# A change to a kernel

A Trainium2 kernel in raw Bass. Each change is traced through the code before it is run; then its result is given, and at the end why.

## The inputs

From the reference program:

~~~python
D_MODEL = 1024
BATCH = 1
SEQ = 512
DEPTH = 2
GRID_W = 64
CTX_LEN = 256
D_MIX = D_MODEL
GROUP_W = D_MIX // 4
HEAD_DIM = 64
NA_HEADS = GROUP_W // HEAD_DIM
NA_WIN_ROWS = 8
NA_WIN_COLS = 16
CONV_CH = GROUP_W
CONV_K = 31
GQA_Q_HEADS = GROUP_W // HEAD_DIM
GQA_KV_HEADS = GQA_Q_HEADS // 2
DIFF_HEADS = 4
DIFF_QK_DIM = GROUP_W // (2 * DIFF_HEADS)
DIFF_V_DIM = 2 * DIFF_QK_DIM
N_EXPERTS = 16
D_EXPERT = D_MODEL
EC_CAPACITY_FACTOR = 2
Q_BLOCK = 128
ROPE_BASE = 10000.0
EPS = 1e-6
IN_SPLITS = (
    NA_HEADS * HEAD_DIM, NA_HEADS * HEAD_DIM, NA_HEADS * HEAD_DIM,
    2 * CONV_CH,
    GQA_Q_HEADS * HEAD_DIM, GQA_KV_HEADS * HEAD_DIM, GQA_KV_HEADS * HEAD_DIM,
    2 * DIFF_HEADS * DIFF_QK_DIM, 2 * DIFF_HEADS * DIFF_QK_DIM, DIFF_HEADS * DIFF_V_DIM,
)
D_IN = sum(IN_SPLITS)
IN_OFFSETS = tuple(int(v) for v in np.cumsum(IN_SPLITS)[:-1])
kernel_name = "hybrid_parallel_group_diffusion_block"
~~~

The reference program's inputs, by name, type and shape:

~~~text
x: float32 [1, 512, 1024]
c: float32 [1, 1024]
ctx: float32 [1, 256, 1024]
c_ctx: float32 [1024]
norm1_g: float32 [2, 1024]
w_mod: float32 [2, 1024, 6144]
b_mod: float32 [2, 6144]
w_in: float32 [2, 1024, 2560]
na_rpb: float32 [2, 4, 15, 31]
conv_dw_w: float32 [2, 31, 256]
conv_dw_b: float32 [2, 256]
conv_ln_g: float32 [2, 256]
conv_ln_b: float32 [2, 256]
conv_pw_w: float32 [2, 256, 256]
conv_pw_b: float32 [2, 256]
gqa_qn_g: float32 [2, 64]
gqa_kn_g: float32 [2, 64]
diff_lq1: float32 [2, 32]
diff_lk1: float32 [2, 32]
diff_lq2: float32 [2, 32]
diff_lk2: float32 [2, 32]
diff_norm_g: float32 [2, 64]
w_out: float32 [2, 1024, 1024]
norm2_g: float32 [2, 1024]
w_router: float32 [2, 1024, 16]
w_gate: float32 [2, 16, 1024, 1024]
w_up: float32 [2, 16, 1024, 1024]
w_down: float32 [2, 16, 1024, 1024]
final_g: float32 [1024]
~~~

## The kernel

This version passes the check below. Parts that the changes do not touch are left out, as marked.

~~~python
from contextlib import ExitStack
import math
import numpy as np
# ... lines 4 to 9 stand in the diff
P = 128
D = 1024
KD = D // P
LAT, CTX = 512, 256
TOK = LAT + CTX
TL, TC = LAT // P, CTX // P
LAYERS = 2
GRID_W, ROWS = 64, LAT // 64
# ... lines 18 to 20 left out
HD = 64
DQ = 32
E = 16
CAP_L, CAP_C = 2 * LAT // E, 2 * CTX // E
# ... lines 25 to 30 left out
PAIRS = E // 2
LAM_INIT = [0.8 - 0.6 * math.exp(-0.3 * l) for l in range(LAYERS)]
NEG = -1.0e30
SMALL = {}
_at = 0
for _name, _n in (("router", KD * E), ("b_mod", 96), ("norm1", 16), ("norm2", 16), ("taps", 2 * TAPS), ("dw_b", 2), ("ln_g", 2),
                  ("ln_b", 2), ("pw_b", 2), ("qn", 1), ("kn", 1), ("dn", 1), ("lam", 4 * DQ),
                  ("final", KD)):
    SMALL[_name] = (_at, _at + _n)
    _at += _n
SMALL_N = _at
# ... lines 42 to 48 stand in the diff
QK_AT = 0
V_AT = QK_AT + 11 * TOK
WORK_AT = V_AT + 6 * 640
ZW = TOK + 4 * HALO
ACCW = ZW - 2 * HALO
# ... lines 54 to 58 left out
TA_AT = TAB_AT + 4 * LAT
TB_AT = TA_AT + TOK
BIAS_DR = 14
BT_AT = WORK_AT
EX_AT = BT_AT + 4 * BIAS_DR * GRID_W
PT_AT = EX_AT + 3 * TOK
# ... lines 65 to 70 stand in the diff
YL_AT = 13056
# ... lines 72 to 88 stand in the diff
    ctx = ExitStack()
    with ctx:
        def sb(name, shape):
            return ctx.enter_context(nc.sbuf_tensor(name, shape, F32))
        ring = sb("ring", [P, RING, KD, BLK])
        h = sb("h", [P, KD, TOK])
        u = sb("u", [P, KD, TOK])
        arena = sb("arena", [P, ARENA])
        small = sb("small", [P, LAYERS, SMALL_N])
        const = sb("const", [P, CONST_N])
        cond = sb("cond", [P, KD, 2])
        cond_t = sb("cond_t", [P, KD, 2])
        cond_w = sb("cond_w", [P, KD, 32])
        mod = sb("mod", [P, LAYERS, 48, 2])
        gain = sb("gain", [P, 2, KD, 2])
        lam = sb("lam", [P, 4])
        qn_s = sb("qn_s", [P, 2])
# ... lines 106 to 115 stand in the diff
            if len(shape) == 2:
                v = v.rearrange("p (a b) -> p a b", b=shape[1])
            if len(shape) == 3:
                v = v.rearrange("p (a b c) -> p a b c", b=shape[1], c=shape[2])
            return v
        def sm(l, name):
            lo, hi = SMALL[name]
            return small[:, l, lo:hi]
        def cst(name, parts=P):
            lo, hi = CONST[name]
            return const[0:parts, lo:hi]
        psf = ps[:, :, :].rearrange("p b n -> p (b n)")
# ... lines 128 to 136 left out
        hn_tmp = [tmp[0], tmp[1], view(ACC_AT, TOK)]
        rope_tmp = [view(ACC_AT + TOK + i * LAT, LAT) for i in range(2)]
        bt = view(BT_AT, 4, BIAS_DR * GRID_W)
        ex = view(EX_AT, 3, TOK)
        pt = view(PT_AT, TOK)
        qst = view(QST_AT, 16, P)
# ... lines 143 to 160 stand in the diff
        used = [ctx.enter_context(nc.semaphore(f"used{s}")) for s in range(RING)]
        names = ("loaded x_loaded stored cond_tanh cond_done mod_mm mod_cp mod_pk mod_ev self0 gain_done lam_dot lam_exp fin_mm fin_sq "
                 "fin_root fin_rinv fin_out").split()
        sig = {n: ctx.enter_context(nc.semaphore(n)) for n in names}
        SINCE = {}
# ... lines 166 to 179 stand in the diff
                "t_dve": (12, 12), "t_act": (12, 0), "o_mm": (12, 12), "o_ev": (12, 12), "y_mm": (2, 2), "y_ev": (2, 2),
                "self": (24, 20)}
        at_sem = {n: ctx.enter_context(nc.semaphore("at_" + n)) for n in ATTN}
        def attn_since(l, kind):
            done = (0, 0) if (l, kind) == (0, "lat") else (TL, 0) if kind == "ctx" else (TL, TC)
            return {n: done[0] * x + done[1] * y for n, (x, y) in ATTN.items()}
        for l in range(LAYERS):
            for n in per_layer:
                sig[n, l] = ctx.enter_context(nc.semaphore(f"{n}_{l}"))
        def parts_of(l, second=False):
            both = [(0, LAT, 0), (LAT, CTX, 1)]
# ... lines 191 to 206 left out
        T_TILES = [("nq", 0, 0, 0), ("nq", 0, 1, 1), ("k", 0, 2, 2), ("k", 0, 3, 3),
# ... lines 208 to 252 left out
        AHEAD = 3
# ... lines 254 to 292 left out
        def _(pe):
# ... lines 294 to 342 left out
            for l in range(LAYERS):
# ... lines 344 to 349 left out
                nt = nv = 0
                pc = parts_of(0)[:2 - l]
                now = None
                for step in P_STEPS:
# ... lines 354 to 361 left out
                    elif what == "t":
                        kind, _, ct, _ = T_TILES[step[1]]
# ... lines 364 to 460 left out
                for kind in kinds(l):
# ... lines 462 to 474 left out
                    def tile(it, first=False, last=False):
# ... lines 476 to 490 left out
                        for i in range(12):
# ... lines 492 to 495 left out
                            src = ex[:, last_score[i] % AHEAD, :]
# ... lines 497 to 541 left out
                if l == 0:
                    pe.wait_ge(sig["mod_ev"], MOD_C + RING * TC)
# ... lines 544 to 548 left out
                pe.wait_ge(sig["c_y", l], since("c_y", l) + 1)
# ... lines 550 to 575 left out
                nt = TL + (TC if l == 0 else 0)
# ... lines 577 to 584 left out
                mm.then_inc(sig["r_grp", l], 1)
                pe.wait_ge(sig["r_cpy", l], since("r_cpy", l) + 1)
# ... lines 587 to 591 left out
                for x in range(2 * nt):
                    if x == UT_FIRST:
                        pe.wait_ge(sig["r_aff", l], since("r_aff", l) + 1)
                        for t in range(nt):
                            mm = pe.transpose(ps[0:E, t // 4, P * (t % 4):P * (t % 4) + P], lg[:, t, :], cst("ident"))
                        mm.then_inc(sig["r_tr", l], 1)
                    if x >= 2:
                        pe.wait_ge(sig["ut_ev", l], since("ut_ev", l) + x - 1)
                    for y in range(4):
# ... lines 601 to 630 stand in the diff
                def block_products(i, bank, cols, stationary, w):
                    for k in range(KD):
                        for c in range(2):
                            if i < 2:
                                mm = pe.matmul(ps[64 * c:64 * c + 64, bank, cols:cols + 256], stationary(k, i),
# ... lines 636 to 639 left out
                                mm = pe.matmul(ps[g:g + 32, bank, cols:cols + 256], stationary(k, 2 + e),
                                               w[e][:, k, 256 * c:256 * c + 256], start=k == 0, stop=k == KD - 1,
                                               tile_position=(0, g))
                        if k == 1:
# ... lines 644 to 660 stand in the diff
                        def transpose_h(i):
                            pe.wait_ge(sig["e_h", l], pp * (2 * NI) + NI * half_p + i + 1)
                            for q in range(4):
                                mm = pe.transpose(ps[:, 2 * i, P * q:P * q + P], h_tok[i][:, P * q:P * q + P], cst("ident"))
                            mm.then_inc(sig["e_ht"], 1)
                        for x in range(4):
                            half, gu = x // 2, x % 2
                            w = []
                            for e in range(2):
# ... lines 670 to 672 left out
                                mm.then_inc(sig["e_gu", l], 1)
# ... lines 674 to 677 left out
                            if both:
                                if x == 0:
                                    pe.wait_ge(sig["e_acc", l], pp * 16 + half_p * 8)
# ... lines 681 to 684 left out
                        for dh in range(2):
                            w = []
                            for i in range(NI):
# ... lines 688 to 692 left out
                                mm.then_inc(sig["e_dn", l], 1)
                                dn += 1
                                count = pp * (2 * DN) + DN * half_p + dn
                                if i == 2:
                                    held = [(n0 + 8 + 2 * dh + e, sig["e_dn", l], count) for e in range(2)]
                                elif not both:
                                    held = [(n, sig["e_dn", l], count)]
                                if dn == 1:
# ... lines 701 to 713 stand in the diff
                                pe.matmul(ps[:, 4 + dt % 2, 0:CTX], yc[:, P * dt:P * dt + P], s_ctx, start=True, stop=True)
                            pe.matmul(ps[:, 6 + dt % 2, :], yl[:, P * dt:P * dt + P], s_lat, start=True,
                                      stop=True).then_inc(sig["e_sc", l], 1)
            for k in range(KD):
                pe.wait_ge(sig["fin_sq"], k + 1)
                pe.matmul(ps[:, 0, :], cst("ones_d"), ex[:, k % 2, 0:LAT], start=k == 0,
                          stop=k == KD - 1).then_inc(sig["fin_mm"], 1)
        @block.scalar
        def _(act):
            act.wait_ge(sig["loaded"], 48)
            act.activation(cond_t[:], cond[:], ACT.Tanh, scale=0.5).then_inc(sig["cond_tanh"], 1)
            def norm(which, l, parts):
                for k in range(KD):
# ... lines 727 to 730 left out
                    elif l:
                        act.wait_ge(sig["e_acc", l - 1], 8 * (PAIRS - 1) + k + 1)
# ... lines 733 to 735 left out
                act.activation(ex[:, 2, 0:t1], bank2(0, t1), ACT.Sqrt, bias=cst("eps")).then_inc(sig[which + "_root", l], 1)
# ... lines 737 to 742 left out
            for l in range(LAYERS):
# ... lines 744 to 749 left out
                nt = nv = 0
                pc = parts_of(0)[:2 - l]
                wc = pc[-1][0] + pc[-1][1]
                for step in P_STEPS:
                    what = step[0]
                    if what == "t":
                        kind, _, _, dst = T_TILES[step[1]]
                        wd = t_width(l, kind)
                        src = bank2(2 * (nt % 2), wd)
                        act.wait_ge(sig["t_mm", l], since("t_mm", l) + nt + 1)
# ... lines 760 to 763 left out
                        else:
                            scale = {"nq": HD ** -0.5, "dq": DQ ** -0.5}.get(kind, 1.0)
# ... lines 766 to 768 left out
                    elif what == "v":
                        _, _, cn, v0 = V_COLS[step[1]]
                        act.wait_ge(sig["v_mm", l], since("v_mm", l) + nv + 1)
                        act.activation(val[:, step[2], v0:v0 + cn], ps[:, 4 + nv % 2, 0:cn],
                                       ACT.Copy).then_inc(sig["v_ev", l], 1)
# ... lines 774 to 781 left out
                    elif what == "c_var":
                        act.wait_ge(sig["c_var", l], since("c_var", l) + 1)
                        act.activation(tmp[2][:, 0:wc], bank2(6, wc), ACT.Sqrt,
                                       bias=cst("eps")).then_inc(sig["c_root", l], 1)
# ... lines 786 to 797 left out
                    elif what == "hn_sq":
                        i = step[1]
                        wd = t_width(l, HN[i][1])
                        act.activation(hn_tmp[i][:, 0:wd], qk[:, HN[i][0], 0:wd], ACT.Square).then_inc(sig["hn_sq", l], 1)
                    elif what == "hn":
                        i = step[1]
                        wd = t_width(l, HN[i][1])
                        act.wait_ge(sig["hn_mm", l], since("hn_mm", l) + i + 1)
                        act.activation(hn_tmp[i][:, 0:wd], bank2(HN_BANK[i], wd), ACT.Sqrt,
                                       bias=cst("eps")).then_inc(sig["hn_root", l], 1)
                act.wait_ge(sig["v_mm", l], since("v_mm", l) + nv)
                act.activation(u[:, 2:4, 0:wc], conv_y[:, :, 0:wc], ACT.Copy).then_inc(sig["c_y", l], 1)
                for kind in kinds(l):
                    s, s0 = at_sem, attn_since(l, kind)
                    lat = kind == "lat"
                    k0, kn, trips = (0, TOK, TL) if lat else (LAT, CTX, TC)
                    def outputs(it):
                        base = it * P + k0
                        act.wait_ge(s["y_mm"], it * 2 + (s0["y_mm"] + 1))
                        act.activation(u[:, 4:8, bass.ds(base, P)], ps[:, 2, :].rearrange("p (a b) -> p a b", b=P),
                                       ACT.Copy).then_inc(s["y_ev"], 1)
                        act.wait_ge(s["y_mm"], it * 2 + (s0["y_mm"] + 2))
                        act.activation(u[:, 0:2, bass.ds(base, P)],
                                       ps[:, 3 if lat else 5, 0:CTX].rearrange("p (a b) -> p a b", b=P),
                                       ACT.Copy).then_inc(s["y_ev"], 1)
                    def tile(it, first=False, last=False):
                        def exp(j, ahead=0):
                            act.wait_ge(s["s_max"], it * 16 + (16 * ahead + s0["s_max"] + nth(j)))
                            src = ex[:, j % AHEAD, 0:kn] if (lat and j >= NA0) else bank2(2 * (j % AHEAD), kn)
                            act.activation(ex[:, j % AHEAD, 0:kn], src, ACT.Exp, bias=negmax[:, j:j + 1],
                                           accum_out=sums[:, j:j + 1]).then_inc(s["s_exp"], 1)
                        if first:
                            for j in EARLY.values():
                                exp(j)
                        else:
                            outputs(it - 1)
                        late = []
                        for i in range(12):
                            if lat:
                                act.wait_ge(s["t_mm"], it * 24 + (s0["t_mm"] + 2 * i + 2))
                                act.activation(pt[:, LAT:TOK], ps[:, 7, 0:CTX], ACT.Copy).then_inc(s["t_act"], 1)
                            for j in late:
                                exp(j)
                            new = new_scores(i)
                            early = 0 if i + 1 in DIFF else 1
                            for j in new[:early]:
                                exp(j)
                            if i in EARLY and not last:
                                exp(EARLY[i], 1)
                            late = new[early:]
                        assert not late
# ... lines 849 to 858 left out
                for i in range(2):
                    act.wait_ge(sig["dn_mm", l], since("dn_mm", l) + i + 1)
                    act.activation(ex[:, i, 0:wc], bank2(2 * i, wc), ACT.Sqrt, bias=cst("eps")).then_inc(sig["dn_root", l], 1)
                act.wait_ge(sig["dn_done", l], since("dn_done", l) + 2)
                norm("n2", l, parts_of(l, True))
                nt = TL + (TC if l == 0 else 0)
                act.wait_ge(sig["r_cp", l], since("r_cp", l) + 1)
                act.activation(lg[:, 0:nt, :], lg[:, 0:nt, :], ACT.Exp).then_inc(sig["r_exp", l], 1)
# ... lines 867 to 883 stand in the diff
                take_gather(0, 0)
                with act.Fori(0, PAIRS // 2) as pp:
                    for half_p in range(2):
                        def tanh(i):
                            if i < 2:
                                act.wait_ge(sig["e_gu", l], pp * 16 + 8 * half_p + 5 + i)
                            else:
                                act.wait_ge(sig["e_cgu"], pp * 8 + 4 * half_p + 3)
                            act.activation(h_tok[i], ps[:, 2 * i, :], ACT.Tanh, scale=0.5).then_inc(sig["e_tanh", l], 1)
                        def h_transposed(i):
                            act.wait_ge(sig["e_ht"], pp * (2 * NI) + (l * 3 * PAIRS + NI * half_p + i + 1))
                            for c in range(2):
                                dst = he[i].rearrange("p (b c q) t -> p b c q t", b=2, c=2)[:, :, c, :, :]
                                src = ps[:, 2 * i, :].rearrange("p (b q c t) -> p b q c t", b=2, q=2, c=2)[:, :, :, c, :]
                                last = act.activation(dst, src, ACT.Copy)
                            last.then_inc(sig["e_hev"], 1)
                        def take_y(dh, i):
                            act.wait_ge(sig["e_dn", l], pp * (2 * DN) + DN * half_p + (DN // 2) * dh + i + 1)
                            act.wait_ge(sig["e_sc", l], pp * 16 + 8 * half_p)
# ... lines 903 to 907 left out
                            last.then_inc(sig["e_y", l], 1)
                        for i in range(NI):
                            if i == 2:
                                h_transposed(0)
                            tanh(i)
                        if not both:
                            h_transposed(0)
# ... lines 915 to 926 stand in the diff
                    act.wait_ge(sig["fin_mm"], k - 1)
                act.activation(ex[:, k % 2, 0:LAT], h[:, k, 0:LAT], ACT.Square).then_inc(sig["fin_sq"], 1)
            act.wait_ge(sig["fin_mm"], KD)
            act.activation(ex[:, 2, 0:LAT], ps[:, 0, :], ACT.Sqrt, bias=cst("eps")).then_inc(sig["fin_root"], 1)
        @block.vector
        def _(dve):
            selfs = {}
            def link(ins, key):
                selfs[key] = selfs.get(key, 0) + 1
                ins.then_inc(sig[key], 1)
                dve.wait_ge(sig[key], selfs[key])
            dve.wait_ge(sig["loaded"], 48)
            for l in range(LAYERS):
                lv = sm(l, "lam").rearrange("p (a b) -> p a b", b=DQ)
                for i in range(2):
                    dve.tensor_tensor_reduce(ex[:, i, 0:DQ], lv[:, 2 * i, :], lv[:, 2 * i + 1, :], 1.0, 0.0, ALU.mult,
                                             ALU.add, lam[:, 2 * l + i:2 * l + i + 1]).then_inc(sig["lam_dot"], 1)
# ... lines 944 to 947 left out
            dve.tensor_copy(cond_w[:, :, :].rearrange("p k (r c) -> p k r c", c=2),
                            cond[:].unsqueeze(2).to_broadcast([P, KD, 16, 2])).then_inc(sig["cond_done"], 1)
# ... lines 950 to 958 left out
            def mod_add(m, bank, l, j):
                dve.wait_ge(sig["mod_pk"], m + 1)
                dve.tensor_tensor(mod[:, l, bass.ds(j * 4, 4), :].rearrange("p (c x) d -> p x c d", x=2),
                                  ps[:, bank, 256:264].rearrange("p (x c d) -> p x c d", x=2, c=2),
                                  bm[:, l, bass.ds(j * 4, 4), :].rearrange("p (c x) d -> p x c d", x=2),
                                  ALU.add).then_inc(sig["mod_ev"], 1)
# ... lines 965 to 968 left out
            def make_gain(l, i):
                g = sm(l, ("norm1", "norm2")[i]).rearrange("p (k c) -> p k c", c=2)
                dve.scalar_tensor_tensor(gain[:, i, :, :], mod[:, l, 24 * i + 8:24 * i + 16, :], 1.0, g, ALU.add,
                                         ALU.mult).then_inc(sig["gain_done"], 1)
# ... lines 973 to 976 left out
            def norm(which, l, parts, inverted=False):
                dve.wait_ge(sig[which + "_root", l], since(which + "_root", l) + 1)
                i = 0 if which == "n1" else 1
                for t0, n, c in parts:
                    if not inverted:
                        invert(l, (t0, n, c))
                    for k in range(KD):
                        dve.scalar_tensor_tensor(u[:, k, t0:t0 + n], h[:, k, t0:t0 + n], gain[:, i, k, c:c + 1],
                                                 ex[:, 2, t0:t0 + n], ALU.mult, ALU.mult).then_inc(sig[which + "_pre", l], 1)
            for l in range(LAYERS):
                me = ("self", l)
# ... lines 988 to 1062 left out
                    dve.tensor_tensor(t, ps[:, 2 * (i % 2), :], tab[:, tb + 1, :], ALU.mult).then_inc(sig["rp_done", l], 1)
                    link(dve.tensor_tensor(qk[:, tile, 0:LAT], qk[:, tile, 0:LAT], tab[:, tb, :], ALU.mult), me)
                    dve.wait_ge(sig["rp_done", l], since("rp_done", l) + i + 1)
                    dve.tensor_tensor(qk[:, tile, 0:LAT], qk[:, tile, 0:LAT], t, ALU.add).then_inc(sig["rp_add", l], 1)
# ... lines 1067 to 1080 left out
                for kind in kinds(l):
# ... lines 1082 to 1085 left out
                    def tile(it, first=False, last=False):
                        cnt = [0]
# ... lines 1088 to 1091 left out
                        def top(j, ahead=0):
# ... lines 1093 to 1096 left out
                            if lat and j >= NA0:
                                off = (6 * GRID_W) - it * (2 * GRID_W)
# ... lines 1099 to 1101 left out
                                src = ex[:, j % AHEAD, 0:kn]
                            else:
                                src = bank2(b, kn)
# ... lines 1105 to 1118 left out
                        for i in range(12):
# ... lines 1120 to 1139 left out
                            dve.tensor_scalar(otok[:, HD * hd:HD * hd + HD], ps[:, 7, o0:o0 + HD], rsum[:, j:j + 1], None,
                                              ALU.mult).then_inc(s["o_ev"], 1)
# ... lines 1142 to 1157 left out
                for i in range(2):
                    dve.wait_ge(sig["dn_root", l], since("dn_root", l) + i + 1)
                    link(dve.reciprocal(ex[:, i, 0:wc], ex[:, i, 0:wc]), me)
                    dve.scalar_tensor_tensor(u[:, 6 + i, 0:wc], u[:, 6 + i, 0:wc], qn_s[:, 1:2], ex[:, i, 0:wc], ALU.mult,
                                             ALU.mult).then_inc(sig["dn_done", l], 1)
# ... lines 1163 to 1176 left out
                nt = TL + (TC if l == 0 else 0)
                dve.wait_ge(sig["r_grp", l], since("r_grp", l) + 1)
                dve.tensor_copy(rt[0:16 * nt, :], ps[0:16 * nt, 2, 0:256]).then_inc(sig["r_cpy", l], 1)
# ... lines 1180 to 1186 left out
                dve.tensor_tensor(lgv, lgv, mx6[:, 0:nt].unsqueeze(2).to_broadcast([P, nt, E]),
                                  ALU.subtract).then_inc(sig["r_cp", l], 1)
                dve.wait_ge(sig["r_exp", l], since("r_exp", l) + 1)
                link(dve.tensor_reduce(mx6[:, 0:nt], lgv, AX.X, ALU.add), me)
                link(dve.reciprocal(mx6[:, 0:nt], mx6[:, 0:nt]), me)
# ... lines 1192 to 1240 stand in the diff
                                                     ALU.mult).then_inc(sig["tap", l], 1)
                            dve.wait_ge(sig["tap", l], pp * (2 * NI) + (2 * TAPS + NI * half_p + i + 1))
                            if i < 2:
                                dve.wait_ge(sig["e_gu", l], pp * 16 + 8 * half_p + 7 + i)
                            else:
                                dve.wait_ge(sig["e_cgu"], pp * 8 + 4 * half_p + 4)
                            dve.tensor_tensor(h_tok[i], h_tok[i], ps[:, 2 * i + 1, :], ALU.mult).then_inc(sig["e_h", l], 1)
                        for dt in range(KD):
                            dve.wait_ge(sig["e_sc", l], pp * 16 + 8 * half_p + dt + 1)
# ... lines 1250 to 1254 left out
                            last.then_inc(sig["e_acc", l], 1)
                dve.wait_ge(sig["e_acc", l], 8 * PAIRS)
# ... lines 1257 to 1259 left out
            for k in range(KD):
                dve.scalar_tensor_tensor(u[:, k, 0:LAT], h[:, k, 0:LAT], sm(0, "final")[:, k:k + 1], ex[:, 2, 0:LAT], ALU.mult,
                                         ALU.mult).then_inc(sig["fin_out"], 1)
        @block.gpsimd
        def _(pool):
            for l in range(LAYERS):
                pool.wait_ge(sig["n1_pre", l], since("n1_pre", l) + 2 * KD)
                pool.memset(z[:, :, :], 0.0).then_inc(sig["z_zero", l], 1)
                pool.dma_start(tab[:, :, :], a["tables"]).then_inc(sig["tables", l], 16)
                pool.dma_start(pw[:], a["pw"][l]).then_inc(sig["layer_in", l], 16)
                pool.wait_ge(sig["c_y", l], since("c_y", l) + 1)
                pool.dma_start(bt[:, :, :], a["rpb"][l]).then_inc(sig["bias_ld", l], 16)
                pool.wait_ge(sig["rp_add", l], since("rp_add", l) + 7)
                pool.memset(qst[:, 0:4, :], 0.0).then_inc(sig["q_zero", l], 1)
                pool.wait_ge(sig["q_zero", l], since("q_zero", l) + 1)
                for kind in kinds(l):
                    s, s0 = at_sem, attn_since(l, kind)
                    k0, trips = (0, TL) if kind == "lat" else (LAT, TC)
                    if kind == "ctx":
                        pool.wait_ge(at_sem["s_mm"], 16 * TL)
                    def stage(g, t0, before):
                        for x, (pn, src, dst, tiles, units) in enumerate(STAGE[g]):
                            pool.tensor_copy(qst[dst:dst + pn, units, :],
                                             qk[src:src + pn, tiles, bass.ds(t0, P)]).then_inc(s["q_st"], 1)
# ... lines 1284 to 1290 left out
                    if kind == "lat":
                        pool.wait_ge(sig["bias_ld", l], since("bias_ld", l) + 16)
                        btv = bt[:, :, :].rearrange("p h (m w) -> p (h m) w", w=GRID_W)
                        pool.tensor_tensor(btv, btv, cst("mask").unsqueeze(1).to_broadcast([P, 4 * BIAS_DR, GRID_W]),
                                           ALU.add).then_inc(sig["bias_done", l], 1)
                    with pool.Fori(1, trips) as it:
                        for g in range(3):
                            pool.wait_ge(s["s_mm"], it * 16 + (s0["s_mm"] - 16 + (NA0 if g < 2 else 16)))
                            stage(g, it * P + k0, it * 10 + s0["q_st"])
# ... lines 1300 to 1322 stand in the diff
        lo, hi = CONST[name]
        c[:, lo:hi] = v
    p = np.arange(P)
    put("ident", np.eye(P))
    put("ones_d", 1.0 / D)
    put("ones_c", 1.0 / 256)
    put("ones_h", (p[:, None] // HD == p[None, :] // HD) / HD)
    put("swap32", p[:, None] == (p[None, :] ^ 32))
    put("swap16", p[:, None] == (p[None, :] ^ 16))
    j = p % GRID_W
# ... lines 1333 to 1341 stand in the diff
    t = np.arange(LAT)
    rows, cols = (t // GRID_W).astype(np.float32), (t % GRID_W).astype(np.float32)
    for i, d in enumerate((HD, DQ)):
        half, nf = d // 2, d // 4
        inv = (1.0 / (np.float32(10000.0) ** (np.arange(nf, dtype=np.float32) / np.float32(nf)))).astype(np.float32)
# ... lines 1347 to 1351 left out
def kernel(x, c, ctx, c_ctx, norm1_g, w_mod, b_mod, w_in, na_rpb, conv_dw_w, conv_dw_b, conv_ln_g, conv_ln_b,
# ... lines 1353 to 1356 left out
    L = LAYERS
# ... lines 1358 to 1366 left out
    cmat, tables = constants()
    small = np.zeros((P, L, SMALL_N), np.float32)
    def put(name, v):
        lo, hi = SMALL[name]
        small[:, :, lo:hi] = np.moveaxis(np.asarray(v).reshape(L, P, -1), 0, 1)
# ... lines 1372 to 1381 left out
    put("qn", np.tile(np.asarray(gqa_qn_g), (1, 2)))
    put("kn", np.tile(np.asarray(gqa_kn_g), (1, 2)))
    put("dn", np.tile(np.asarray(diff_norm_g), (1, 2)))
# ... lines 1385 to 1394 left out
    rpb = np.zeros((L, 4, 15, 2 * GRID_W - 1), np.float32)
    rpb[..., GRID_W - WIN_C:GRID_W - WIN_C + 2 * WIN_C - 1] = np.asarray(na_rpb)
    j, w = np.arange(GRID_W)[:, None], np.arange(GRID_W)[None, :]
    rpb = rpb[..., w - j + GRID_W - 1]
    rpb = np.stack([rpb[:, :, 1 - r:1 - r + BIAS_DR] for r in range(2)], 1)
    rpb = np.ascontiguousarray(rpb.transpose(0, 1, 4, 2, 3, 5)).reshape(L, P, 4, BIAS_DR * GRID_W)
# ... lines 1401 to 1407 stand in the diff
    nc = bacc.Bacc("TRN2", target_bir_lowering=False, num_devices=1)
    args = {n: nc.dram_tensor("in_" + n, v.shape, F32, kind="ExternalInput").ap() for n, v in arrays.items()}
    out = nc.dram_tensor("out_t", (P, KD, LAT), F32, kind="ExternalOutput").ap()
    program(nc, args, out)
# ... lines 1412 to 1414 left out
~~~

## The check

Each version is built for the chip and then run in the instruction-level simulator with its race detector on. The run must end, and the outputs must be finite and agree with the reference within bounds. A version can fail by a data race, a semaphore race, a deadlock, NaN or inf, wrong values, a read of memory that it has not written, or a refusal by the build. The simulator fills memory that was never written with NaN and refuses most reads of bytes that still belong to an earlier tile.

## Change 1, to the kernel above

~~~diff
--- before.py
+++ after.py
@@ -4,6 +4,8 @@
 import concourse.bass as bass
 from concourse import mybir
 F32 = mybir.dt.float32
+I32 = mybir.dt.int32
+U32 = mybir.dt.uint32
 ALU = mybir.AluOpType
 ACT = mybir.ActivationFunctionType
 AX = mybir.AxisListType
@@ -42,7 +44,7 @@
 CONST = {}
 _at = 0
 for _name, _n in (("ident", P), ("ones_d", P), ("ones_c", P), ("ones_h", P), ("swap32", P), ("swap16", P),
-                  ("mask", GRID_W), ("iota", 64), ("j_lat", 1), ("j_ctx", 1), ("eps", 1), ("pick", 4)):
+                  ("mask", GRID_W), ("eps", 1), ("pick", 4)):
     CONST[_name] = (_at, _at + _n)
     _at += _n
 CONST_N = _at
@@ -65,6 +67,8 @@
 QST_AT = PT_AT + TOK
 OT_AT = QST_AT + 16 * P
 UTOK_AT = 0
+XT_AT = 0
+XC_AT = XT_AT + D
 XE_AT = UTOK_AT + 6 * D
 HE_AT = XE_AT + 2 * KD * 192
 HTOK_AT = HE_AT + 3 * KD * 64
@@ -72,17 +76,16 @@
 YC_AT = YL_AT + D
 SL_AT = YC_AT + D
 SC_AT = SL_AT + LAT
-GL_AT = SC_AT + CTX
-GC_AT = GL_AT + TL * P
-PBL_AT = GC_AT + TC * 64
-PBC_AT = PBL_AT + 2 * LAT
-PTOK_AT = PBC_AT + 2 * CTX
-LG_AT = PTOK_AT + 6 * (E + 2)
-AFFT_AT = LG_AT + 6 * E
-WRK_AT = AFFT_AT + TOK
-CUM_AT = WRK_AT + TOK
-POS_AT = CUM_AT + TOK
-ARENA = max(OT_AT + 6 * P, TB_AT + TOK, POS_AT + TOK)
+IOTA_AT = SC_AT + CTX
+LG_AT = IOTA_AT + LAT
+WRK_AT = LG_AT + 6 * E
+VAL_AT = WRK_AT + LAT
+IDX_AT = VAL_AT + 64
+RK_AT = IDX_AT + 64
+SLOT_AT = RK_AT + 4 * P
+RT_AT = SLOT_AT + 64
+TK = 48
+ARENA = max(OT_AT + 6 * P, TB_AT + TOK, RT_AT + 256)
 assert EX_AT <= ACC_AT
 assert HTOK_AT + 3 * 512 <= YL_AT
 def program(nc, a, out):
@@ -106,10 +109,12 @@
         negmax = sb("negmax", [P, 16])
         sums = sb("sums", [P, 16])
         rsum = sb("rsum", [P, 16])
-        top8 = sb("top8", [E, 8])
+        rows_l = ctx.enter_context(nc.sbuf_tensor("rows_l", [P, PAIRS], I32))
+        rows_c = ctx.enter_context(nc.sbuf_tensor("rows_c", [64, PAIRS], I32))
+        ranks = ctx.enter_context(nc.sbuf_tensor("ranks", [TK, 64], U32))
         mx6 = sb("mx6", [P, 12])
         ps = ctx.enter_context(nc.psum_tensor("ps", [P, 8, 512], F32))
-        route = nc.dram_tensor("route", [E, 2, TOK], F32, kind="Internal").ap()
+        u_rows = nc.dram_tensor("u_rows", [TOK, D], F32, kind="Internal").ap()
         def view(at, *shape, parts=P):
             n = int(np.prod(shape))
             v = arena[0:parts, at:at + n]
@@ -143,18 +148,19 @@
         pw = view(PW_AT, 2, 256)
         otok = view(OT_AT, TOK)
         utok = view(UTOK_AT, 6, D)
-        gl, gc = view(GL_AT, TL, P), view(GC_AT, TC, 64)
+        xt, xc = view(XT_AT, D), view(XC_AT, D)
         s_lat, s_ctx = view(SL_AT, LAT), view(SC_AT, CTX)
         yl, yc = view(YL_AT, D), view(YC_AT, D)
-        pbl, pbc = view(PBL_AT, 2, LAT), view(PBC_AT, 2, CTX)
-        ptok = view(PTOK_AT, 6, E + 2)
-        rt = view(CUM_AT, 256)
+        iota = view(IOTA_AT, LAT)
+        rk = view(RK_AT, 4, P, parts=TK)
+        wrk, top = view(WRK_AT, LAT, parts=TK), view(VAL_AT, 64, parts=TK)
+        slot_l, gate_l = view(SLOT_AT, PAIRS), view(SLOT_AT + 8, PAIRS)
+        slot_c, gate_c = view(SLOT_AT + 16, PAIRS // 2), view(SLOT_AT + 24, PAIRS // 2)
+        rt = view(RT_AT, 256)
         MOD_TOK = {"start": [view(EX_AT + i * 256, 256) for i in range(2)], "in": [view(TA_AT, 256), view(TB_AT, 256)],
                    "context": [view(PT_AT + (1 + i) * CTX, CTX) for i in range(2)],
                    "out": [view(PT_AT + i * 256, 256) for i in range(2)]}
         lg = view(LG_AT, 6, E)
-        afft, wrk = view(AFFT_AT, TOK, parts=E), view(WRK_AT, TOK, parts=E)
-        cum, pos = view(CUM_AT, TOK, parts=E), view(POS_AT, TOK, parts=E)
         he = [view(HE_AT + i * KD * 64, KD, 64) for i in range(3)]
         h_tok = [view(HTOK_AT + i * 512, 512) for i in range(3)]
         filled = [ctx.enter_context(nc.semaphore(f"filled{s}")) for s in range(RING)]
@@ -166,14 +172,14 @@
         for names_, n_ in (("n1_sq n1_mm n2_sq n2_mm o_mm o_ev", 8), ("n1_pre n1_u n2_pre n2_u", 16), ("t_mm t_ev", 15),
                            ("v_mm v_ev", 18), ("q_zero z_done c_sq c_lin c_tanh c_pw c_out dn_sq dn_mm dn_root dn_done", 2),
                            ("n1_root n2_root z_zero c_mean c_cent c_var c_root c_act bias_done r_mm r_cp r_exp r_aff r_tr "
-                            "r_afft r_pos r_ptr c_y r_grp r_cpy", 1), ("tables layer_in", 16), ("hn_sq hn_mm hn_root hn_done", 3),
-                           ("rp_mm rp_done rp_add", 7), ("bias_ld", 16), ("r_store", 32), ("ut_mm ut_ev", 12)):
+                            "r_afft r_rank r_ptr r_rows r_slot c_y r_grp r_cpy", 1), ("tables layer_in", 16), ("hn_sq hn_mm hn_root hn_done", 3),
+                           ("rp_mm rp_done rp_add", 7), ("bias_ld", 16), ("iota_ld", 16), ("ut_mm ut_ev", 12)):
             for n in names_.split():
                 SINCE[n] = n_
                 sig[n, 0] = sig[n, 1] = ctx.enter_context(nc.semaphore(n))
         def since(n, l):
             return l * SINCE[n]
-        per_layer = "tap e_clear e_bc e_s e_g e_xmm e_xev e_gu e_tanh e_h e_dn e_y e_sc e_acc self".split()
+        per_layer = "tap e_clear u_st e_s e_g e_xmm e_xev e_gu e_tanh e_h e_dn e_y e_sc e_acc self".split()
         for n in ("e_ht", "e_hev", "e_cgu"):
             sig[n] = ctx.enter_context(nc.semaphore(n))
         ATTN = {"q_st": (10, 10), "s_mm": (16, 16), "s_max": (16, 16), "s_exp": (16, 16), "p_diff": (4, 4), "t_mm": (24, 12),
@@ -601,30 +607,26 @@
                         mm = pe.transpose(ps[:, 4 + x % 2, P * y:P * y + P],
                                           u[:, 4 * (x % 2) + y, P * (x // 2):P * (x // 2) + P], cst("ident"))
                     mm.then_inc(sig["ut_mm", l], 1)
-                pe.wait_ge(sig["r_pos", l], since("r_pos", l) + 1)
-                for t in range(nt):
-                    mm = pe.transpose(ps[:, 3, E * t:E * t + E], pos[:, P * t:P * t + P], cst("ident", E)[:, 0:E])
-                mm.then_inc(sig["r_ptr", l], 1)
                 both = l == 0
                 XW = 192 if both else P
+                tk = TK if both else E
+                pe.wait_ge(sig["r_rank", l], since("r_rank", l) + 1)
+                for x in range(4 if both else 2):
+                    mm = pe.transpose(ps[:, 3, tk * x:tk * x + tk], rk[0:tk, x, :], cst("ident", tk)[:, 0:tk])
+                mm.then_inc(sig["r_ptr", l], 1)
                 pe.wait_ge(sig["ut_ev", l], since("ut_ev", l) + 2 * nt)
                 pe.wait_ge(sig["mod_ev"], 2 * MOD_BLOCKS)
                 xe = [view(XE_AT + i * KD * 192, KD, XW) for i in range(2)]
-                def gather(buf, cnt, dts=range(KD)):
-                    pe.wait_ge(sig["e_g", l], cnt + 1)
-                    for dt in dts:
-                        pe.wait_ge(sig["e_xev", l], cnt * 8 + max(dt - 1, 0))
-                        b = 6 + dt % 2
-                        if both:
-                            lo = ps[:, b, 0:XW].rearrange("p (x y) -> p x y", y=64)[:, 0:3:2, :]
-                        else:
-                            lo = ps[:, b, 0:XW]
-                        for t in range(TL):
-                            mm = pe.matmul(lo, utok[:, t, P * dt:P * dt + P], gl[:, t, :], start=t == 0, stop=t == TL - 1)
-                        if both:
-                            for t in range(TC):
-                                mm = pe.matmul(ps[:, b, 64:128], utok[:, TL + t, P * dt:P * dt + P], gc[:, t, :],
-                                               start=t == 0, stop=t == TC - 1)
+                def gather(buf, cnt, groups=range(4)):
+                    pe.wait_ge(sig["e_g", l], (cnt + 1) * (32 if both else 16))
+                    for g in groups:
+                        pe.wait_ge(sig["e_xev", l], cnt * 4 + max(g - 1, 0))
+                        for y in range(2):
+                            d0 = P * (2 * g + y)
+                            mm = pe.transpose(ps[:, 6 + g % 2, XW * y:XW * y + P], xt[:, d0:d0 + P], cst("ident"))
+                            if both:
+                                mm = pe.transpose(ps[:, 6 + g % 2, XW * y + P:XW * y + 192], xc[0:64, d0:d0 + P],
+                                                  cst("ident", 64)[:, 0:64])
                         mm.then_inc(sig["e_xmm", l], 1)
                 NI = 3 if both else 2
                 DN = 3 * 2 if both else 2 * 2
@@ -644,17 +646,17 @@
                             while held:
                                 release(held.pop(0))
                     return mm
-                pe.wait_ge(sig["e_clear", l], 1)
                 gather(0, 0)
+                pe.wait_ge(sig["r_slot", l], since("r_slot", l) + 1)
                 with pe.Fori(0, PAIRS // 2) as pp:
                     for half_p in range(2):
                         buf = half_p
-                        pe.wait_ge(sig["e_xev", l], pp * 16 + (half_p + 1) * 8)
+                        pe.wait_ge(sig["e_xev", l], pp * 8 + (half_p + 1) * 4)
                         n0 = at["exp", l] + 12 * half_p
                         held = []
                         ht0 = pp * (2 * NI) + (l * 3 * PAIRS + NI * half_p)
                         def tokens(k, i):
-                            x0 = (0, 128, 64, 96)[i] if both else 64 * i
+                            x0 = (0, 64, 128, 160)[i]
                             return xe[buf][:, k, x0:x0 + (64 if i < 2 else 32)]
                         def hidden(k, i):
                             return he[i][:, k, :] if i < 2 else he[2][:, k, 32 * (i - 2):32 * (i - 2) + 32]
@@ -701,13 +703,13 @@
                                     for ii in range(1, NI):
                                         transpose_h(ii)
                                     pe.wait_ge(sig["e_acc", l], (pp * 2 + half_p) * 8)
-                                    gather(1 - buf, pp * 2 + half_p + 1, range(4))
-                        gather(1 - buf, pp * 2 + half_p + 1, range(4, KD))
+                                    gather(1 - buf, pp * 2 + half_p + 1, range(2))
+                        gather(1 - buf, pp * 2 + half_p + 1, range(2, 4))
                         while held:
                             release(held.pop(0))
                         pe.wait_ge(sig["e_s", l], pp * 2 + half_p + 1)
                         pe.wait_ge(sig["e_y", l], pp * (2 * DN) + DN * half_p + DN)
-                        pe.wait_ge(sig["e_xev", l], (pp * 2 + half_p + 2) * 8)
+                        pe.wait_ge(sig["e_xev", l], (pp * 2 + half_p + 2) * 4)
                         for dt in range(KD):
                             pe.wait_ge(sig["e_acc", l], pp * 16 + half_p * 8 + max(dt - 1, 0))
                             if both and half_p:
@@ -867,17 +869,25 @@
                 for x in range(2 * nt):
                     if x == UT_FIRST:
                         act.wait_ge(sig["r_tr", l], since("r_tr", l) + 1)
-                        act.activation(afft[:, 0:P * nt], psf[0:E, 0:P * nt], ACT.Copy, scale=0.5).then_inc(sig["r_afft", l], 1)
+                        if l == 0:
+                            act.wait_ge(sig["e_clear", l], 1)
+                            act.activation(wrk[32:48, 0:CTX], psf[0:E, LAT:TOK], ACT.Copy, scale=0.5)
+                        act.activation(wrk[0:E, :], psf[0:E, 0:LAT], ACT.Copy, scale=0.5).then_inc(sig["r_afft", l], 1)
                     act.wait_ge(sig["ut_mm", l], since("ut_mm", l) + x + 1)
                     act.activation(utok[:, x // 2, 512 * (x % 2):512 * (x % 2) + 512], ps[:, 4 + x % 2, :],
                                    ACT.Copy).then_inc(sig["ut_ev", l], 1)
+                    if x % 2:
+                        act.wait_ge(sig["ut_ev", l], since("ut_ev", l) + x + 1)
+                        act.dma_start(u_rows[P * (x // 2):P * (x // 2) + P, :], utok[:, x // 2, :]).then_inc(sig["u_st", l], 16)
                 both = l == 0
                 XW = 192 if both else P
                 xe = [view(XE_AT + i * KD * 192, KD, XW) for i in range(2)]
-                def take_gather(buf, cnt, dts=range(KD)):
-                    for dt in dts:
-                        act.wait_ge(sig["e_xmm", l], cnt * 8 + dt + 1)
-                        act.activation(xe[buf][:, dt, :], ps[:, 6 + dt % 2, 0:XW], ACT.Copy).then_inc(sig["e_xev", l], 1)
+                def take_gather(buf, cnt, groups=range(4)):
+                    for g in groups:
+                        act.wait_ge(sig["e_xmm", l], cnt * 4 + g + 1)
+                        act.activation(xe[buf][:, 2 * g:2 * g + 2, :],
+                                       ps[:, 6 + g % 2, 0:2 * XW].rearrange("p (a b) -> p a b", b=XW),
+                                       ACT.Copy).then_inc(sig["e_xev", l], 1)
                 NI = 3 if both else 2
                 DN = 3 * 2 if both else 2 * 2
                 act.wait_ge(sig["ut_ev", l], since("ut_ev", l) + 2 * nt)
@@ -915,12 +925,12 @@
                         take_y(0, 0)
                         for i in range(1, NI):
                             h_transposed(i)
-                        take_gather(1 - half_p, pp * 2 + half_p + 1, range(4))
+                        take_gather(1 - half_p, pp * 2 + half_p + 1, range(2))
                         for i in range(1, NI):
                             take_y(0, i)
                         for i in range(NI):
                             take_y(1, i)
-                        take_gather(1 - half_p, pp * 2 + half_p + 1, range(4, KD))
+                        take_gather(1 - half_p, pp * 2 + half_p + 1, range(2, 4))
             for k in range(KD):
                 act.wait_ge(sig["e_acc", LAYERS - 1], 8 * (PAIRS - 1) + k + 1)
                 if k >= 2:
@@ -1192,49 +1202,55 @@
                 dve.tensor_tensor(lgv, lgv, mx6[:, 0:nt].unsqueeze(2).to_broadcast([P, nt, E]),
                                   ALU.mult).then_inc(sig["r_aff", l], 1)
                 dve.wait_ge(sig["r_afft", l], since("r_afft", l) + 1)
-                wt = P * nt
-                link(dve.tensor_copy(wrk[:, 0:wt], afft[:, 0:wt]), me)
-                groups = [(0, LAT, CAP_L)] + ([(LAT, CTX, CAP_C)] if l == 0 else [])
-                for t0, n, cap in groups:
-                    for r in range(cap // 8):
-                        link(dve.max(top8[:], wrk[:, t0:t0 + n]), me)
-                        link(dve.match_replace(wrk[:, t0:t0 + n], top8[:], wrk[:, t0:t0 + n], -1.0), me)
-                link(dve.tensor_scalar(wrk[:, 0:wt], wrk[:, 0:wt], 0.0, None, ALU.is_lt), me)
-                for t0, n, cap in groups:
-                    link(dve.tensor_tensor_scan(cum[:, t0:t0 + n], wrk[:, t0:t0 + n], wrk[:, t0:t0 + n], 0.0, ALU.add,
-                                                ALU.max), me)
-                link(dve.tensor_tensor(pos[:, 0:wt], cum[:, 0:wt], wrk[:, 0:wt], ALU.mult), me)
-                dve.tensor_scalar(pos[:, 0:wt], pos[:, 0:wt], -1.0, None, ALU.add).then_inc(sig["r_pos", l], 1)
+                both = l == 0
+                tk = TK if both else E
+                for r in range(8):
+                    best, at8 = top[0:tk, 8 * r:8 * r + 8], ranks[0:tk, 8 * r:8 * r + 8]
+                    link(dve.max(best, wrk[0:tk, :]), me)
+                    last = dve.max_index(at8, best, wrk[0:tk, :])
+                    if r < 7:
+                        link(last, me)
+                        link(dve.match_replace(wrk[0:tk, :], best, wrk[0:tk, :], -1.0), me)
+                link(last, me)
+                for x, (src, n) in enumerate(((ranks, 64), (top, 64), (ranks, 32), (top, 32))[:4 if both else 2]):
+                    last = dve.tensor_copy(rk[0:tk, x, :].rearrange("p (c j) -> p c j", j=n),
+                                           src[0:tk, 0:n].unsqueeze(1).to_broadcast([tk, P // n, n]))
+                last.then_inc(sig["r_rank", l], 1)
+                dve.wait_ge(sig["r_ptr", l], since("r_ptr", l) + 1)
+                for e in range(2):
+                    part = slice(64 * e, 64 * e + 64)
+                    last = dve.tensor_copy(rows_l[part, :], ps[part, 3, e:E:2])
+                if both:
+                    for e in range(2):
+                        part = slice(32 * e, 32 * e + 32)
+                        last = dve.tensor_scalar(rows_c[part, :], ps[part, 3, 2 * tk + 32 + e:2 * tk + 48:2], float(LAT), None,
+                                                 ALU.add)
+                last.then_inc(sig["r_rows", l], 1)
+                for e in range(2):
+                    part = slice(64 * e, 64 * e + 64)
+                    dve.tensor_copy(slot_l[part, :], ps[part, 3, e:E:2])
+                    last = dve.tensor_copy(gate_l[part, :], ps[part, 3, tk + e:tk + E:2])
+                if both:
+                    for e in range(4):
+                        part = slice(32 * e, 32 * e + 32)
+                        dve.tensor_copy(slot_c[part, :], ps[part, 3, 2 * tk + 32 + e:2 * tk + 48:4])
+                        last = dve.tensor_copy(gate_c[part, :], ps[part, 3, 3 * tk + 32 + e:3 * tk + 48:4])
+                last.then_inc(sig["r_slot", l], 1)
+                dve.wait_ge(sig["r_slot", l], since("r_slot", l) + 1)
+                dve.wait_ge(sig["iota_ld", l], since("iota_ld", l) + 16)
                 if l == 0:
                     dve.wait_ge(sig["mod_ev"], 2 * MOD_BLOCKS)
-                both = l == 0
-                dve.wait_ge(sig["e_clear", l], 1)
-                dve.wait_ge(sig["r_ptr", l], since("r_ptr", l) + 1)
-                link(dve.tensor_copy(ptok[:, 0:nt, 0:E], ps[:, 3, 0:E * nt].rearrange("p (t e) -> p t e", e=E)), me)
-                def one_hot(cnt, off):
-                    dve.wait_ge(sig["e_xmm", l], cnt * 8)
-                    last = dve.tensor_tensor(gl[:, :, :].rearrange("p t (e j) -> p t e j", j=64),
-                                             cst("iota").unsqueeze(1).unsqueeze(1).to_broadcast([P, TL, 2, 64]),
-                                             ptok[:, 0:TL, bass.ds(off, 2)].unsqueeze(3).to_broadcast([P, TL, 2, 64]),
-                                             ALU.is_equal)
-                    if both:
-                        last = dve.tensor_tensor(gc[:, :, :].rearrange("p t (e j) -> p t e j", j=32),
-                                                 cst("iota")[:, 0:32].unsqueeze(1).unsqueeze(1).to_broadcast([P, TC, 2, 32]),
-                                                 ptok[:, TL:TL + TC, bass.ds(off, 2)].unsqueeze(3).to_broadcast([P, TC, 2, 32]),
-                                                 ALU.is_equal)
-                    last.then_inc(sig["e_g", l], 1)
-                one_hot(0, 0)
                 NI = 3 if both else 2
                 with dve.Fori(0, PAIRS // 2) as pp:
                     for half_p in range(2):
-                        dve.wait_ge(sig["e_bc", l], (pp * 2 + half_p + 1) * 16 * (4 if both else 2))
                         dve.wait_ge(sig["e_sc", l], (pp * 2 + half_p) * 8)
-                        last = dve.scalar_tensor_tensor(s_lat, pbl[:, 0, :], cst("j_lat"), pbl[:, 1, :], ALU.is_equal, ALU.mult)
+                        pair = bass.ds(pp * 2 + half_p, 1)
+                        last = dve.tensor_scalar(s_lat, iota, slot_l[:, pair], gate_l[:, pair], ALU.is_equal, ALU.mult)
                         if both and half_p:
-                            last = dve.scalar_tensor_tensor(s_ctx, pbc[:, 0, :], cst("j_ctx"), pbc[:, 1, :], ALU.is_equal,
-                                                            ALU.mult)
+                            pair = bass.ds(pp, 1)
+                            last = dve.tensor_scalar(s_ctx, iota[:, 0:CTX], slot_c[:, pair], gate_c[:, pair], ALU.is_equal,
+                                                     ALU.mult)
                         last.then_inc(sig["e_s", l], 1)
-                        one_hot(pp * 2 + half_p + 1, pp * 4 + (2 * half_p + 2))
                         for i in range(NI):
                             dve.wait_ge(sig["e_tanh", l], pp * (2 * NI) + NI * half_p + i + 1)
                             dve.scalar_tensor_tensor(h_tok[i], h_tok[i], 1.0, ps[:, 2 * i, :], ALU.add,
@@ -1300,23 +1316,20 @@
                 nt = TL + (TC if l == 0 else 0)
                 pool.wait_ge(sig["n2_pre", l], since("n2_pre", l) + KD * len(parts_of(l, True)))
                 both = l == 0
-                pool.memset(ptok[:, :, :], -1.0).then_inc(sig["e_clear", l], 1)
-                pool.wait_ge(sig["r_pos", l], since("r_pos", l) + 1)
-                pool.dma_start(route[:, 0, 0:P * nt], pos[:, 0:P * nt]).then_inc(sig["r_store", l], 16)
-                pool.dma_start(route[:, 1, 0:P * nt], afft[:, 0:P * nt]).then_inc(sig["r_store", l], 16)
-                pool.wait_ge(sig["r_store", l], since("r_store", l) + 32)
-                pool.wait_ge(sig["e_clear", l], 1)
-                with pool.Fori(0, PAIRS // 2) as pp:
-                    for half_p in range(2):
-                        pool.wait_ge(sig["e_s", l], pp * 2 + half_p)
-                        for e in range(2):
-                            expert = bass.ds(pp * 4 + (2 * half_p + e), 1)
-                            src = route[expert, :, 0:LAT].to_broadcast([64, 2, LAT])
-                            pool.dma_start(pbl[64 * e:64 * e + 64, :, :], src).then_inc(sig["e_bc", l], 16)
-                            if both:
-                                r0 = 64 * half_p + 32 * e
-                                src = route[expert, :, LAT:TOK].to_broadcast([32, 2, CTX])
-                                pool.dma_start(pbc[r0:r0 + 32, :, :], src).then_inc(sig["e_bc", l], 16)
+                if both:
+                    pool.memset(wrk, -1.0).then_inc(sig["e_clear", l], 1)
+                pool.dma_start(iota, a["iota"]).then_inc(sig["iota_ld", l], 16)
+                pool.wait_ge(sig["u_st", l], 16 * nt)
+                pool.wait_ge(sig["r_rows", l], since("r_rows", l) + 1)
+                for n in range(PAIRS + 1):
+                    p = n % PAIRS
+                    if n:
+                        pool.wait_ge(sig["e_xmm", l], 4 * n)
+                    pool.indirect_dma_start(xt, None, u_rows[:, :], bass.IndirectOffsetOnAxis(rows_l[:, p:p + 1], 0)
+                                            ).then_inc(sig["e_g", l], 16)
+                    if both:
+                        pool.indirect_dma_start(xc[0:64, :], None, u_rows[:, :], bass.IndirectOffsetOnAxis(rows_c[:, p:p + 1], 0)
+                                                ).then_inc(sig["e_g", l], 16)
 def constants():
     c = np.zeros((P, CONST_N), np.float32)
     def put(name, v):
@@ -1333,9 +1346,6 @@
     start = np.clip(j - WIN_C // 2, 0, GRID_W - WIN_C)[:, None]
     w = np.arange(GRID_W)[None, :]
     put("mask", np.where((w >= start) & (w < start + WIN_C), 0.0, NEG))
-    put("iota", np.arange(64)[None, :])
-    put("j_lat", (p % 64)[:, None])
-    put("j_ctx", (p % 32)[:, None])
     put("eps", EPS)
     put("pick", (p[:, None] // 64 == np.arange(4)[None, :] // 2) & (p[:, None] % 32 == np.arange(4)[None, :] % 2))
     tables = np.zeros((P, 4, LAT), np.float32)
@@ -1401,7 +1411,7 @@
     arrays = {
         "x": np.ascontiguousarray(np.moveaxis(stream.T.reshape(KD, P, TOK), 0, 1)),
         "cond": np.ascontiguousarray(np.stack([cols(np.asarray(c)[0]), cols(c_ctx)], -1)),
-        "const": cmat, "tables": tables, "small": small, "rpb": rpb,
+        "const": cmat, "tables": tables, "iota": np.tile(np.arange(LAT, dtype=np.float32), (P, 1)), "small": small, "rpb": rpb,
         "w_mod": blocks(w_mod), "w_in": blocks(w_in), "w_out": blocks(w_out), "w_exp": w_exp,
         "pw": np.ascontiguousarray(np.moveaxis(np.asarray(conv_pw_w).reshape(L, 2, P, 256), 1, 2)),
     }
~~~

### Trace

1. The diff in order.
 - Header and `CONST`: adds `I32`, `U32`; drops `iota`, `j_lat`, `j_ctx`.
 - Arena: xt/xc at 0; new IOTA, LG, WRK, VAL, RK, SLOT, RT offsets; `ARENA` recomputed.
 - Tensors: `rows_l`, `rows_c`, `ranks`; DRAM `u_rows` replaces `route`; new views.
 - Semaphores: `r_rank`, `r_rows`, `r_slot`, `iota_ld`, `u_st` come in; `r_pos`, `r_store`, `e_bc` go out.
 - PE: rank transposes into bank 3; gather becomes transposes of xt/xc into banks 6/7, four groups; new `tokens` offsets.
 - ACT: affinities into `wrk`; stores of `utok` to `u_rows`; take_gather by two k-tiles.
 - DVE: eight rounds of max, max_index, match_replace; rows, slots, gates; s_lat and s_ctx from iota.
 - Pool: memset wrk, iota load, nine rounds of indirect DMA.
 - Host: `iota` array.

2. Arena numbers. YL 13056, YC 14080, SL 15104, SC 15616, IOTA 15872 to 16384, LG to 16480, WRK to 16992, VAL to 17056, IDX to 17120, RK to 17632, SLOT to 17696, RT to 17952. BT_AT is 12288, EX_AT is 15872 and PT_AT 18176, OT end 21760. The new end lies below it, so the arena does not grow. The routing buffers now lie inside `ex` (15872 to 18176).

3. Is `ex` still in use when they are written? Pool waits `n2_pre` for its full count before `memset(wrk)` and the iota DMA. `n2_pre` follows the root, which follows the PE reads of ex[0], ex[1]; the DVE reads of ex[2] are what it counts. lg and rt are DVE writes after PE products of the finished u (the exact wait of the router product is in left-out lines; rt's copy waits `r_grp`). Do the next users of `ex` overwrite live data? Layer 1's norm and the final norm wait `e_acc` at 8*(PAIRS-1)+k+1, at least 57. DVE issues that only after the eighth s_lat and, in layer 0, the last s_ctx, the last reads of iota and slots. Closed, and both layers reload iota (`since` 16).

4. Could xt (0 to 1024) and xc (1024 to 2048) destroy utok tiles 0 and 1 too early? Pool waits `u_st` >= 16*nt, 96 for layer 0, the sum of all stores, so no partial completion can satisfy it. Each store waits `ut_ev` since + x + 1 at odd x, covering both halves. PE no longer reads utok. Closed by `pool.wait_ge(sig["u_st", l], 16 * nt)`.

5. wrk. Layer 0: Pool fills 48 rows with -1; ACT waits `e_clear` 1, writes rows 32:48 columns 0:256 from psf 512:768 (bank 1, the transposes of t=4,5), then rows 0:16 from bank 0, and increments `r_afft` on the second. ScalarE is strict FIFO, so the one increment on the second stands for both. Rows 16:32 and the right half of 32:48 hold -1, never unwritten bytes. Layer 1 reads only rows 0:16, all 512 columns written.

6. Top-k. Round 0: max into top[0:8], linked; max_index into ranks, linked; match_replace, linked. Round 7: max, max_index, then `link(last, me)` after the loop. So every same-engine read-after-write here has a wait; by the Trainium skill's VectorE page the DRAIN alone does not make one safe. Capacity 64 is 8 rounds; context takes the first 32. Positive affinities are never confused with -1. Is `top` shadowed by DVE's `def top(j, ahead=0)`? That def is indented inside `tile`, hence local to it. Closed.

7. rk. x=0 is ranks repeated twice, x=1 values, x=2 ranks[0:32] four times, x=3 values. Transposed at tk=48, bank 3 columns 0, 48, 96, 144, to 192. Partition 64e+j, column expert gives ranks[expert, j]. `e:E:2` yields experts e, e+2, ..., eight, matching PAIRS. Context: 96+32+e up to 144 step 2, eight; step 4 gives four for slot_c, expert 4pp+e at rows 32e. Gates: tk+e to tk+16 (48 to 64), and 144+32+e. Layer 1: tk=16, columns 0:16 and 16:32. All sizes agree. Partition slices start at 0, 32, 64, 96. Context rows add 512, so indices stay within 0 to 767. The all -1 rows 16:32 give unused finite columns.

8. Is bank 3 overwritten by the gate products before DVE has read it? PE does gather(0,0) in banks 6 and 7, then waits `r_slot`, incremented by the last of the bank-3 copies. Closed. The wait for `e_clear` on PE went away with ptok, its only purpose.

9. Gather handshake, layer 0. n=0: both DMAs issue, e_g reaches 32; PE waits 32. Groups 0 to 3 increment e_xmm to 4. Pool n=1 waits 4, so xt is free; rows for n=1 come in, e_g 64. A middle trip, pp=1, half 1: the next cnt is 4, waits 160, five pairs of DMAs. Last: cnt 8 waits 288; Pool n=8 waits e_xmm 32 and reloads pair 0. Two DMAs share e_g, but the wait asks for their full sum and no later one is in flight, so the warning about shared DMA semaphores does not bite. Layer 1: 16 each, last 144.

10. Can Pool's e_xmm wait and PE's e_g wait form a cycle? Gather cnt-1 finishes groups 2,3 before the previous scatter; Pool then proceeds without needing anything from the next block. ACT takes groups 0,1, then y, then 2,3, in PE's order. PE group 2 waits e_xev cnt*4+1, which is group 0's evacuation from bank 6. No cycle.

11. Bank columns: XW*y gives 0:128, 128:192, 192:320, 320:384, one bank. ACT reads 0:384 as [2,192] into xe k-tiles 2g, 2g+1. tokens offsets 0, 64, 128, 160 follow latent 128, then context 64. Layer 1: 0, 64 in XW=128. PE waits (cnt+1)*4 before the block and (cnt+2)*4 before the scatter reuses banks 6/7. `e_acc` is waited before the next gather writes them. Good.

12. s_lat: DVE waits e_sc of the previous scatter, its own r_slot, and iota_ld. `tensor_scalar` compares iota with slot and multiplies by gate; both pointer scalars are fp32, as the skill asks. slot_l[64e+j] is the token rank used by the gather, so scatter and gather name the same token. The pointer scalars use `bass.ds(pp*2+half_p, 1)`, a loop-register offset. The printed code uses register offsets for tensor operands only; the Trainium skill does not say whether a scalar pointer may take one. This remains as a build risk. s_ctx is made at half 1 with slot_c[:, pp], rows 64*half+32*e, as before.

13. Layer turnover. u_rows is rewritten by ACT in layer 1 after PE has waited e_g 288, so the last gather has read it. rows_l likewise. iota, slot_l and `ranks` are remade in layer 1. The indirect DMAs are issued from GpSimd, the engine the skill gives for them; the stores from ACT are plain fp32 copies.

14. Weighing. No fault was found: counts, banks and ranges close. The riskiest new access is the indirect write of xt over utok, closed by `pool.wait_ge(sig["u_st", l], 16 * nt)`, and its reuse by `pool.wait_ge(sig["e_xmm", l], 4 * n)`. What remains is a possible build refusal of the register-offset scalar pointers. The forecast is a pass.

Verdict before the run: it passes the check (chance of passing: 77 in 100).

### Result

The version passed the check. It also gave the right result on a Trainium2 chip.

## Why change 1 passed

A near version failed with a data race:

~~~text
PsumBankConflict: PSUM bank conflict (core 0): PE WRITE(ps) and the earlier DVE READ(ps) both use PSUM bank 3, partitions 0-31, and nothing orders them: the earlier instruction is DVE instruction #668 and engine PE is only synchronized with DVE instructions through #662.
Prior Instruction I-8838 : DVE TensorCopy out=[dt.float32@arena_set+17656:[[21760, 32], [1, 4]]] in=[dt.float32@ps_set+1712:[[4096, 32], [4, 4]]] 
[cut]
~~~

From that version to this one:

~~~diff
--- before.py
+++ after.py
@@ -648,4 +648,5 @@
                     return mm
                 gather(0, 0)
+                pe.wait_ge(sig["r_slot", l], since("r_slot", l) + 1)
                 with pe.Fori(0, PAIRS // 2) as pp:
                     for half_p in range(2):
@@ -1235,5 +1236,6 @@
                         dve.tensor_copy(slot_c[part, :], ps[part, 3, 2 * tk + 32 + e:2 * tk + 48:4])
                         last = dve.tensor_copy(gate_c[part, :], ps[part, 3, 3 * tk + 32 + e:3 * tk + 48:4])
-                link(last, me)
+                last.then_inc(sig["r_slot", l], 1)
+                dve.wait_ge(sig["r_slot", l], since("r_slot", l) + 1)
                 dve.wait_ge(sig["iota_ld", l], since("iota_ld", l) + 16)
                 if l == 0:
@@ -1320,7 +1322,8 @@
                 pool.wait_ge(sig["u_st", l], 16 * nt)
                 pool.wait_ge(sig["r_rows", l], since("r_rows", l) + 1)
-                for p in range(PAIRS):
-                    if p:
-                        pool.wait_ge(sig["e_xmm", l], 4 * p)
+                for n in range(PAIRS + 1):
+                    p = n % PAIRS
+                    if n:
+                        pool.wait_ge(sig["e_xmm", l], 4 * n)
                     pool.indirect_dma_start(xt, None, u_rows[:, :], bass.IndirectOffsetOnAxis(rows_l[:, p:p + 1], 0)
                                             ).then_inc(sig["e_g", l], 16)
~~~

The easiest place to break is PSUM bank 3. DVE reads rows, slots and gates from it in several copies, while PE soon writes it again in the expert block. Semaphore order must cover the last copy, not the last row copy. `last.then_inc(sig["r_slot", l], 1)` with PE's `pe.wait_ge(sig["r_slot", l], since("r_slot", l) + 1)` before the `Fori` does so.

The near version had only `link(last, me)`, a wait on DVE itself. PE was ordered through #662. Counting back from #668, a `gate_c` copy (input 1712 = 3·512 + 176, with 176 = 3·48 + 32; output 17656 = 17632 + 24), #662 is the last `rows_c` write (a `tensor_scalar`), so the likely path is `r_rows`, Pool, `e_g`, PE. The message does not name which PE write; likely an expert product into bank 3.

The rule, in the message and the PSUM page: two engines on one bank and 32-partition quadrant must be ordered, whatever the addresses.

The near version's Pool loop also had 8 trips: `e_g` would end at 256 in layer 0, while PE's gather with cnt 8 waits for 288, a likely hang. The message shown for that version reports only the race, so the hang is inferred from the code. `range(PAIRS + 1)` supplies the ninth.

The trace in hindsight. The forecast was right. Step 8 decided it: it asked whether bank 3 is overwritten before DVE has read it and closed that with `r_slot`. Step 9 closed the other repaired place: nine trips, 288 for layer 0 and 144 for layer 1. Two steps carry a loose statement. Step 8 speaks of the gate products, yet `tanh(i)` reads the gates from bank 2*i, so bank 3 takes the second (up) product of i = 1, the one DVE reads as `ps[:, 2 * i + 1, :]`. Step 12 says that the skill asks for fp32 pointer scalars; it allows any 1-, 2- or 4-byte dtype and asks that the two share one, which they do. Recounted: EX_AT 15872, OT end 21760 (the message's stride), bank-3 columns to 192. Step 12's doubt, a register offset on a scalar pointer, is settled: it builds, and ran right on the chip. Steps 3 and 7 were sound. Step 3 rests partly on left-out lines for the router product's wait, and step 8's "its only purpose" for `e_clear` is a guess.

To carry over. When several copies read one PSUM bank and an earlier one already releases another engine down a chain, check that the next writer of that bank waits on the last copy. When a loop prefetches one item beyond the last, check that the producer runs that extra trip.
